# A change to a kernel

A Trainium2 kernel in Tile for eight cores. Each change is traced through the code before it is run; then its result is given, and at the end why.

## The inputs

From the reference program:

~~~python
D_MODEL = 1024
BATCH = 1
SEQ = 512
DEPTH = 1
CTX_LEN = 256
GRID_W = 64
D_SSD = 1024
SSD_HEAD_DIM = 64
SSD_HEADS = D_SSD // SSD_HEAD_DIM
SSD_GROUPS = 4
SSD_HPG = SSD_HEADS // SSD_GROUPS
SSD_STATE = 128
SSD_CONV = 5
SSD_CHUNK = 128
D_CONV = 1024
SC_WIDTH = 3
D_MIX = D_SSD + D_CONV
XBC_DIM = D_SSD + 2 * SSD_GROUPS * SSD_STATE
IN_COLS = D_SSD + XBC_DIM + 2 * SSD_HEADS + 3 * D_CONV
PEER_HEADS = 8
PEER_N_KEYS = 128
PEER_N_EXPERTS = PEER_N_KEYS * PEER_N_KEYS
PEER_TOPK = 16
PEER_QUERY_DIM = 256
PEER_HALF = PEER_QUERY_DIM // 2
PEER_BLOCK = 128
N_MOD = 6
EPS = 1e-6
kernel_name = "hymba_ssd_shortconv_peer_prefix_block"
_drawn_inputs = setup_float32
def setup_float32(seed: int = 0) -> dict:
    key = jax.random.key(0)
    ks = jax.random.split(key, 24)
    nrm = lambda k, shape, s: jax.random.normal(k, shape, jnp.float32) * s
    gain = lambda k, n: 1.0 + nrm(k, (DEPTH, n), 0.05)
    u = jax.random.uniform(ks[10], (DEPTH, 2, SSD_HEADS), jnp.float32)
    dt0 = jnp.exp(u * (np.log(0.1) - np.log(0.001)) + np.log(0.001)).astype(jnp.float32)
    dt_bias = dt0 + jnp.log(-jnp.expm1(-dt0))
    a_log = jnp.log(jax.random.uniform(ks[11], (DEPTH, 2, SSD_HEADS), jnp.float32, 1.0, 16.0))
    return {
        'x': nrm(ks[0], (BATCH, SEQ, D_MODEL), 1.0),
        'c': nrm(ks[1], (BATCH, D_MODEL), 1.0),
        'ctx': nrm(ks[2], (BATCH, CTX_LEN, D_MODEL), 1.0),
        'c_ctx': nrm(ks[3], (D_MODEL,), 1.0),
        'w_ada': nrm(ks[4], (DEPTH, D_MODEL, N_MOD * D_MODEL), 0.5 * D_MODEL ** -0.5),
        'b_ada': nrm(ks[5], (DEPTH, N_MOD * D_MODEL), 0.02),
        'g_pre_mix': gain(ks[6], D_MODEL),
        'g_post_mix': gain(ks[7], D_MODEL),
        'g_pre_ffn': gain(ks[8], D_MODEL),
        'g_post_ffn': gain(ks[9], D_MODEL),
        'w_in': nrm(ks[12], (DEPTH, D_MODEL, IN_COLS), D_MODEL ** -0.5),
        'ssd_conv_w': nrm(ks[13], (DEPTH, SSD_CONV, XBC_DIM), SSD_CONV ** -0.5),
        'ssd_conv_b': nrm(ks[14], (DEPTH, XBC_DIM), 0.02),
        'ssd_dt_bias': dt_bias,
        'ssd_a_log': a_log,
        'ssd_d': 1.0 + nrm(ks[15], (DEPTH, SSD_HEADS), 0.1),
        'ssd_norm_g': gain(ks[16], D_SSD),
        'sc_conv_w': nrm(ks[17], (DEPTH, SC_WIDTH, D_CONV), SC_WIDTH ** -0.5),
        'sc_norm_g': gain(ks[18], D_CONV),
        'w_out': nrm(ks[19], (DEPTH, D_MIX, D_MODEL), D_MIX ** -0.5),
        'peer_w_q': nrm(ks[20], (DEPTH, D_MODEL, PEER_HEADS * PEER_QUERY_DIM), D_MODEL ** -0.5),
        'peer_keys': nrm(ks[21], (DEPTH, PEER_HEADS, 2, PEER_N_KEYS, PEER_HALF), PEER_HALF ** -0.5),
        'peer_u': nrm(ks[22], (DEPTH, PEER_N_EXPERTS, D_MODEL), D_MODEL ** -0.5),
        'peer_v': nrm(ks[23], (DEPTH, PEER_N_EXPERTS, D_MODEL), D_MODEL ** -0.5),
    }
def setup_float32(seed=0):
    import zlib
    import numpy as np
    out = dict(_drawn_inputs(seed))
    spreads = {}
    factors = {'g_post_ffn': 3.797}
    for name, (base, spread) in spreads.items():
        noise = np.random.default_rng([zlib.crc32(name.encode()), seed]).standard_normal(out[name].shape)
        drawn = base * np.exp(spread * noise) if base else spread * noise
        out[name] = __import__('jax').numpy.asarray(drawn.astype(out[name].dtype))
    for name, factor in factors.items():
        out[name] = (out[name] * factor).astype(out[name].dtype)
    return out
def setup_inputs():
    return {k: jnp.asarray(v).astype(jnp.bfloat16) for k, v in setup_float32(0).items()}
~~~

## The kernel

This version passes the check below. Parts that the changes do not touch are left out, as marked.

~~~python
import concourse.bass as bass
from concourse import mybir
DBG = None
F32 = mybir.dt.float32
F16 = mybir.dt.float16
BF = mybir.dt.bfloat16
U16 = mybir.dt.uint16
AF = mybir.ActivationFunctionType
OP = mybir.AluOpType
AX = mybir.AxisListType
GROUPS = [list(range(8))]
EPS = 1e-6
NEG = -3.0e38
LNEXP = "natural_log_exp_and_others"
def input_shard_spec():
    e = ("core_a", "core_b", "hbm")
    return {
        "peer_w_q": (None, None, e),
        "peer_keys": (None, e, None, None, None),
        "peer_u": (None, e, None),
        "peer_v": (None, e, None),
    }
def kernel(tc, ins, outs):
    nc = tc.nc
    V, S, P, T, Y = nc.vector, nc.scalar, nc.gpsimd, nc.tensor, nc.sync
    ds = bass.ds
    pid = nc.partition_id()
    def dump(name, ap, shape=None):
        if DBG is None:
            return
        t = nc.dram_tensor("dbg_" + name, list(ap.shape), ap.dtype)
        DBG["dbg_" + name] = 1
        Y.dma_start(out=t[:], in_=ap)
    def tt(out, a, b, op, e=V):
        return e.tensor_tensor(out=out, in0=a, in1=b, op=op)
    def ts(out, a, s1, op0, s2=None, op1=None, e=V, **k):
        if op1 is None:
            return e.tensor_scalar(out=out, in0=a, scalar1=s1, scalar2=None, op0=op0, **k)
        return e.tensor_scalar(out=out, in0=a, scalar1=s1, scalar2=s2, op0=op0, op1=op1, **k)
    def stt(out, a, s, b, op0, op1, **k):
        return V.scalar_tensor_tensor(out=out, in0=a, scalar=s, in1=b, op0=op0, op1=op1, **k)
    def act(out, a, f, **k):
        return S.activation(out=out, in_=a, func=f, **k)
    def bc(ap, shape):
        return ap.broadcast_to(shape)
    def sync(a, b, why):
        tc.add_manual_dep(getattr(a, "ins", a), getattr(b, "ins", b).name,
                          mybir.DependencyInfo(mybir.DependencyClass.Sync, mybir.DependencyReason.DATA), reason=why)
    def settab(name):
        S.preload_act_table_set(name)
    actt = act
# ... lines 52 to 55 left out
    ET = mybir.EngineType
    with ExitStack() as st:
# ... lines 58 to 60 left out
        def K(shape, dt, name):
            return keep.tile(shape, dt, name=name)
        def PS(shape, dt, tag, bufs):
            return ps.tile(shape, dt, tag=tag, bufs=bufs, name=tag)
        mid = tc.sbuf_pool(name="mid", bufs=1)
        midp = mid.__enter__()
        def M(shape, dt, name, **k):
            return midp.tile(shape, dt, name=name, **k)
        bulk = []
        def ld(e, out, in_, depth=2, after=None):
            i = e.dma_start(out=out, in_=in_)
            if len(bulk) >= depth:
                sync(i, bulk[-depth], "load pacing")
            if after is not None:
                sync(i, after, "an exchange goes first")
            bulk.append(i)
        cc16 = M([16, 128], BF, "cc16")
        Y.dma_start(out=cc16[0:8, :], in_=ins["c"][0].rearrange("(k p) -> k p", p=128))
        S.dma_start(out=cc16[8:16, :], in_=ins["c_ctx"].rearrange("(k p) -> k p", p=128))
        settab(LNEXP)
        xb = M([128, 6, 1024], BF, "xb")
        Y.dma_start(out=xb[:, 2:4, :], in_=x[0, 256:512].rearrange("(t p) d -> p t d", p=128))
        Y.dma_start(out=xb[:, 0:2, :], in_=x[0, 0:256].rearrange("(t p) d -> p t d", p=128))
        wadaA = M([128, 8, 256], BF, "wadaA")
        Y.dma_start(out=wadaA[:], in_=w_ada[:, :, ds(pid * 256, 256)])
        bulk.append(Y.dma_start(out=xb[:, 4:6, :], in_=ctx[0].rearrange("(t p) d -> p t d", p=128)))
        idf = K([128, 128], F32, "idf")
        P.memset(idf[:], 0.0)
        P.affine_select(out=idf[:], in_=idf[:], pattern=[[-1, 128]], base=0, channel_multiplier=1,
                        compare_op=OP.not_equal, fill=1.0)
        vr = M([128, 128], BF, "vr")
        V.memset(vr[:], 0.0)
        eps = K([128, 1], F32, "eps")
# ... lines 94 to 99 left out
        V.tensor_copy(out=idb[:], in_=idf[:])
        idh = K([128, 128], F16, "idh")
        V.tensor_copy(out=idh[:], in_=idf[:])
# ... lines 103 to 105 left out
        P.dma_start(out=vr[0:5, :], in_=cw[:, ds(pid * 128, 128)])
        P.dma_start(out=vr[5:10, :], in_=cw[:, ds(hp * 128 + 1024, 128)])
        P.dma_start(out=vr[10:15, :], in_=cw[:, ds(hp * 128 + 1536, 128)])
        P.dma_start(out=vr[15:16, :], in_=cb_[:, ds(pid * 128, 128)])
        P.dma_start(out=vr[16:17, :], in_=cb_[:, ds(hp * 128 + 1024, 128)])
        P.dma_start(out=vr[17:18, :], in_=cb_[:, ds(hp * 128 + 1536, 128)])
        P.dma_start(out=vr[18:21, :], in_=ins["sc_conv_w"][0][:, ds(pid * 128, 128)])
        Y.dma_start(out=vr[24:32, :], in_=ins["g_pre_mix"].rearrange("o (k p) -> (o k) p", p=128))
        Y.dma_start(out=vr[40:88, :], in_=ins["b_ada"].rearrange("o (k p) -> (o k) p", p=128))
        win = M([128, 8, 7, 128], BF, "win")
        wdt = M([128, 8, 32], BF, "wdt")
        def ldseg(i, off, after=None):
            ld(Y, win[:, :, i, :], w_in[:, :, ds(off, 128)], 2, after)
        ldseg(1, pid * 128 + 1024)
        dtb = M([128, 2, 2], BF, "dtb")
        Y.dma_start(out=dtb[:], in_=ins["ssd_dt_bias"][0][:, ds(pid * 2, 2)].unsqueeze(0).broadcast_to([128, 2, 2]))
        alog = M([128, 2, 2], BF, "alog")
        Y.dma_start(out=alog[:], in_=ins["ssd_a_log"][0][:, ds(pid * 2, 2)].unsqueeze(0).broadcast_to([128, 2, 2]))
        dsk = M([128, 2], BF, "dsk")
        Y.dma_start(out=dsk[:], in_=ins["ssd_d"][:, ds(pid * 2, 2)].broadcast_to([128, 2]))
        pcT = PS([128, 16], BF, "B", 2)
        T.transpose(out=pcT[:], in_=cc16[:], identity=idb[0:16, 0:16])
        cx = M([128, 16], F32, "cx")
        V.tensor_copy(out=cx[:], in_=pcT[:])
# ... lines 130 to 132 left out
        V.reciprocal(out=ec[:], in_=ec[:])
# ... lines 134 to 137 left out
        V.tensor_copy(out=csil[:, 0:2, :], in_=pc2)
        tt(cres[:], pc2, csil[:, 0:2, :], OP.subtract)
        V.tensor_copy(out=csil[:, 2:4, :], in_=cres[:])
# ... lines 141 to 145 left out
        def squares(t):
            j1 = M([128, 1024], BF, "junkA", tag="T2", bufs=1)
            act(j1[:], xb[:, t, :], AF.Square, accum_out=ssx[:, t:t + 1])
            j2 = M([128, 1024], BF, "junkV", tag="T1", bufs=1)
            stt(j2[:], xb[:, t + 1, :], 1.0, xb[:, t + 1, :], OP.mult, OP.mult, accum_out=ssx[:, t + 1:t + 2])
        def scales(t):
            sl = slice(t, t + 2)
            actt(rx[:, sl], ssx[:, sl], AF.Ln, scale=1.0 / 1024, bias=eps[:])
            actt(rx[:, sl], rx[:, sl], AF.Exp, scale=-0.5)
            for a in (t, t + 1):
                ts(dr[:, a, 0, :], idh[:], rx[:, a:a + 1], OP.mult)
            V.tensor_copy(out=r16[:, sl], in_=rx[:, sl])
            tt(rl[:, sl], rx[:, sl], r16[:, sl], OP.subtract)
            for a in (t, t + 1):
                ts(dr[:, a, 1, :], idh[:], rl[:, a:a + 1], OP.mult)
        hT = M([128, 8, 768], F16, "hT")
        ptk = {}
        def trans(k, t0, dst, toff, first, last, zs=(0, 1)):
            for z in zs:
                for t in (t0, t0 + 1):
                    T.matmul(out=dst[:, t - toff, :], lhsT=xb[:, t, 128 * k:128 * k + 128], rhs=dr[:, t, z, :],
                             start=(first and z == 0 and t == t0), stop=(last and z == 1 and t == t0 + 1),
                             skip_group_check=True)
        def ada_mm(w, nb, tag="B", bufs=2):
            pm = PS([128, nb, 4], F32, tag, bufs)
            for j in range(nb):
                for k in range(8):
                    T.matmul(out=pm[:, j, :], lhsT=w[:, k, 128 * j:128 * j + 128], rhs=csil[:, :, k],
                             start=(k == 0), stop=(k == 7))
            return pm
        def ada_ag(pm, nb, name, stream):
            tmp = M([128, nb, 2], F32, name + "t")
            V.tensor_copy(out=tmp[:], in_=pm[:, :, 2:4])
            snd = M([128, nb, 2], F32, name)
            ev = tt(snd[:], pm[:, :, 0:2], tmp[:], OP.add)
            rcv = M([128, 8, nb * 2], F32, name + "r")
            with tc.collective(replica_groups=GROUPS, shared_outs=[rcv[:]], sems=1, stream=stream) as c:
                inc = c.remote_dma_broadcast_einops(rcv[:], snd[:].rearrange("p a b -> p (a b)"), remote_sem=c.sems[0],
                                                    repeat="R p f -> S p R f")
                c.wait_inc(c.sems[0], inc, acquire=[rcv[:]])
            return rcv[:].rearrange("p r (j c) -> p (r j) c", c=2), ev
        for k, tg in enumerate(("A", "A", "A", "C", "U", "S")):
# ... lines 188 to 202 left out
        ldseg(6, pid * 128 + 5152)
        ldseg(4, pid * 128 + 3104)
        ldseg(0, pid * 128)
        wadaB = M([128, 8, 512], BF, "wadaB")
        for h in range(2):
            ld(Y, wadaB[:, :, 256 * h:256 * h + 256], w_ada[:, :, ds(pid * 512 + 2048 + 256 * h, 256)], 2)
        vr2 = M([40, 128], BF, "vr2")
        for i, nm in enumerate(("g_pre_ffn", "ssd_norm_g", "sc_norm_g", "g_post_mix", "g_post_ffn")):
            Y.dma_start(out=vr2[8 * i:8 * i + 8, :], in_=ins[nm].rearrange("o (k p) -> (o k) p", p=128))
        kn = M([128, 2, 128], BF, "kn")
        ld(Y, kn[:], ins["peer_keys"][0].rearrange("h o n d -> n (h o) d"), 2)
        xo = M([64, 1024], BF, "xo")
        Y.dma_start(out=xo[:], in_=x[0, ds(pid * 64, 64), :])
        wq = K([128, 8, 256], BF, "wq")
        ld(Y, wq[:], ins["peer_w_q"][0].rearrange("(k p) n -> p k n", p=128), 2)
        wo = M([128, 16, 1024], BF, "wo")
        wov = ins["w_out"][0].rearrange("(s p) n -> p s n", p=128)
        uT = K([128, 16, 8, 128], BF, "uT")
        uraw = uT[:].rearrange("p i k e -> p i (k e)")
        uv = ins["peer_u"][0].rearrange("(i p) d -> p i d", p=128)
        for i in (4, 5, 6, 7, 0, 1, 2, 3):
            ld(Y, wo[:, 2 * i:2 * i + 2, :], wov[:, 2 * i:2 * i + 2, :], 2)
        def ldu(i, after=None):
            ld(Y, uraw[:, 2 * i:2 * i + 2, :], uv[:, 2 * i:2 * i + 2, :], 2, after)
        for i in range(6):
# ... lines 228 to 235 left out
        T.transpose(out=pvr[:], in_=vr[:], identity=idb[:])
        vec = K([128, 128], F32, "vec")
        V.tensor_copy(out=vec[:, 0:88], in_=pvr[:, 0:88])
# ... lines 239 to 248 left out
        tt(shA[:], modA[:, 0:8, :], bc(bc2[:, 0:8], [128, 8, 2]), OP.add)
        def hevac(k, sl, src, c):
            if k % 2 == 0:
                act(hT[:, k, sl], src, AF.Identity, scale=gsA[:, k, c:c + 1], bias=shA[:, k, c:c + 1])
            else:
                ts(hT[:, k, sl], src, gsA[:, k, c:c + 1], OP.mult, shA[:, k, c:c + 1], OP.add)
        for k in range(8):
            hevac(k, slice(0, 512), ptk[k][:].rearrange("p a b -> p (a b)"), 0)
        def tri(name, op, sgn, dt):
            t = M([128, 128], dt, name)
            P.affine_select(out=t[:], in_=ones[:], pattern=[[-sgn, 128]], base=0, channel_multiplier=sgn,
                            compare_op=op, fill=0.0)
            return t
# ... lines 262 to 266 left out
        def mkdiag(js):
            for j in js:
                c_ = j if j < 15 else j + 3
                ts(diag[:, j, :], idb[:], vec[:, c_:c_ + 1], OP.mult)
# ... lines 271 to 284 left out
        def ctx_trans(k):
            pt = PS([128, 2, 2, 128], F32, "B", 2)
            for a in range(2):
                trans(k + a, 4, pt[:, a], 4, a == 0, a == 1)
            for a in range(2):
                hevac(k + a, slice(512, 768), pt[:, a].rearrange("p a b -> p (a b)"), 1)
        def proj(seg, lat):
            pp = PS([128, 512 if lat else 256], F32, "A", 3)
            for k in range(8):
                T.matmul(out=pp[:], lhsT=win[:, k, seg, :], rhs=hT[:, k, 0:512] if lat else hT[:, k, 512:768],
                         start=(k == 0), stop=(k == 7))
            return pp
        raws, rawcs = {}, {}
        def rawlat(seg):
            raws[seg] = raw = M([128, 8, 68], F16, f"raw{seg}")
            P.memset(raw[:, :, 0:2], 0.0)
            P.memset(raw[:, :, 66:68], 0.0)
            pp = proj(seg, True)
            act(raw[:, :, 2:66], pp[:].rearrange("p (r t) -> p r t", r=8), AF.Identity)
        def rawctx(seg):
            rawcs[seg] = rawc = M([128, 260], F16, f"rawc{seg}")
            P.memset(rawc[:, 0:2], 0.0)
            P.memset(rawc[:, 258:260], 0.0)
            ppc = proj(seg, False)
            V.tensor_copy(out=rawc[:, 2:258], in_=ppc[:])
# ... lines 310 to 336 left out
        V.tensor_copy(out=ah[:], in_=a4f)
# ... lines 338 to 343 left out
        def decay1(d, h):
            pEs[d, h] = pE = PS([128, 4, 128], F32, "CU"[h], 1)
            for c in range(4):
                j = 4 * c + 2 * d + h
                T.matmul(out=pE[:, c, :], lhsT=bc(ah[:, j:j + 1], [128, 128]), rhs=tr16[d][0][:],
                         start=(c == 0), stop=False, skip_group_check=True)
                T.matmul(out=pE[:, c, :], lhsT=bc(al[:, j:j + 1], [128, 128]), rhs=tr16[d][1][:],
                         start=False, stop=(c == 3), skip_group_check=True)
            Eds[d, h] = Ee = M([128, 512], F16, f"Ee{d}{h}")
            actt(Ee[:], pE[:].rearrange("p c l -> p (c l)"), AF.Exp)
        def decay2(d, h):
            pE = pEs[d, h]
            T.matmul(out=pE[:], lhsT=idb[:], rhs=bc(mk[d][:].unsqueeze(1), [128, 4, 128]), start=False, stop=True,
                     skip_group_check=True)
            L = M([128, 4, 128], F16, f"L{d}{h}")
            for c in range(4):
                j = 4 * c + 2 * d + h
                actt(L[:, c, :], pE[:, c, :], AF.Exp, bias=ncs[:, d, j:j + 1])
            Lds[d, h] = L
# ... lines 363 to 391 left out
        V.tensor_copy(out=gc[:], in_=pgc[:])
# ... lines 393 to 395 left out
        T.transpose(out=pvr2[:], in_=vr2[:], identity=idb[0:40, 0:40])
        V.tensor_copy(out=vec[:, 88:128], in_=pvr2[:])
# ... lines 398 to 401 left out
        V.tensor_copy(out=kT[:], in_=pk[:])
# ... lines 403 to 406 left out
        V.tensor_copy(out=xoT[:], in_=pxo[:])
# ... lines 408 to 410 left out
        gb = M([128, 512], F32, "gb", tag="T4", bufs=1)
        scT = M([128, 512], F16, "scT")
        yallA = M([128, 8, 64], F16, "yallA")
        yallB = M([128, 8, 64], F16, "yallB")
        def a2a(dst, src, stream):
            with tc.collective(replica_groups=GROUPS, shared_outs=[dst], sems=1, stream=stream) as c:
                inc = c.remote_dma_broadcast_einops(dst, src, remote_sem=c.sems[0], rearrange="R p S f -> S p R f")
                c.wait_inc(c.sems[0], inc, acquire=[dst])
        settab("silu_and_others")
        cT = {}
# ... lines 421 to 433 left out
        zs = M([128, 512], F32, "zs")
# ... lines 435 to 458 left out
        S.copy(out=cb16[:], in_=pcb[:])
        py = PS([128, 512], F32, "S", 1)
        T.matmul(out=py[:], lhsT=diag[:, 18, :], rhs=xsT[:, 0:512], start=True, stop=False, skip_group_check=True)
# ... lines 462 to 470 left out
        def gate_x(d, h):
            Mx = M([128, 512], F16, f"Mx{d}{h}")
            tt(Mx[:], cb16[:], Lds[d, h][:].rearrange("p c l -> p (c l)"), OP.mult)
            Mxs[d, h] = Mx
        def ydiag(d, h):
            for c in range(4):
                sl = slice(128 * c, 128 * c + 128)
                T.matmul(out=py[64 * h:64 * h + 64, sl], lhsT=xdt[:, c, d, h, :], rhs=Mxs[d, h][:, sl], start=False,
                         stop=False, skip_group_check=True)
        def yinter(d, h, c, last=False):
            sl = slice(128 * c, 128 * c + 128)
            T.matmul(out=py[64 * h:64 * h + 64, sl], lhsT=hen[:, d, c, 64 * h:64 * h + 64], rhs=Css[d, h][:, sl],
                     start=False, stop=last, skip_group_check=True)
        def states(i):
            pSs[i] = pS = PS([128, 2, 128], F32, "BABAA"[i], 2 if "BABAA"[i] == "B" else 3)
            for d, sq in ((0, fseq), (1, bseq)):
                t = sq[i]
                T.matmul(out=pS[:, d, :], lhsT=btok[:, t, :], rhs=xw[:, t, d].rearrange("p h f -> p (h f)"),
                         start=True, stop=True)
        def step(i):
            pS = pSs[i]
            for d, sq in ((0, fseq), (1, bseq)):
                if i == 0:
                    V.tensor_copy(out=hst[:, d], in_=pS[:, d])
                    continue
                for h in range(2):
                    hs = slice(64 * h, 64 * h + 64)
                    stt(hst[:, d, hs], hst[:, d, hs], edv[:, 2, sq[i], d, h:h + 1], pS[:, d, hs], OP.mult, OP.add)
                act(hen[:, d, sq[i + 1], :], hst[:, d, :], AF.Identity)
# ... lines 500 to 508 left out
        psc = PS([128, 512], F32, "U", 1)
# ... lines 510 to 522 left out
            for h in range(2):
                yinter(d, h, c)
        ydiag(1, 0)
        for d, c in ((0, 2), (1, 1)):
            for h in range(2):
                yinter(d, h, c)
        tt(scT[:], psc[:], gb[:], OP.mult)
        a2a(yallB[:], scT[:].rearrange("p (s f) -> p s f", s=8), "s0")
        ydiag(1, 1)
        for d, c in ((0, 3), (1, 0)):
            for h in range(2):
                yinter(d, h, c, d == 1 and h == 1)
        yg = M([128, 512], F16, "yg")
        evY = tt(yg[:], py[:], zs[:], OP.mult)
        a2a(yallA[:], yg[:].rearrange("p (s f) -> p s f", s=8), "s2")
        settab(LNEXP)
        dump("hT", hT[:])
        dump("xsT", xsT[:])
        dump("BT", BT[:])
        dump("CT", CT[:])
        dump("yg", yg[:])
        dump("scT", scT[:])
        pus = {}
        def ub(i, tag):
            pus[i] = pu = PS([128, 8, 128], BF, tag, {"A": 3, "U": 1, "C": 1, "B": 2}[tag])
            for k in range(8):
                T.transpose(out=pu[:, k, :], in_=uT[:, i, k, :], identity=idb[:])
        def ue(i, e):
            if e == "D":
                return V.tensor_copy(out=uT[:, i], in_=pus[i][:])
            return S.copy(out=uT[:, i], in_=pus[i][:])
        ysq = M([128, 2, 8, 64], BF, "ysq")
        Rr = M([128, 7, 64], F32, "Rr")
        yn = M([128, 16, 64], F16, "yn")
        yscA = M([128, 8, 64], F32, "yscA", tag="T3", bufs=1)
        yscB = M([128, 8, 64], F32, "yscB", tag="T4", bufs=1)
        pmix = [PS([128, 4, 64], F32, "S", 1), PS([128, 4, 64], F32, "C", 1)]
        blk = [128, 8, 64]
        def over(ap):
            return bc(ap.unsqueeze(2), blk)
        def mix(order, first=-1, last=-1, bs=range(8)):
            for s in order:
                for b in bs:
                    T.matmul(out=pmix[b // 4][:, b % 4, :], lhsT=wo[:, s, 128 * b:128 * b + 128], rhs=yn[:, s, :],
                             start=(s == first and b % 4 == 0), stop=(s == last and b % 4 == 3), skip_group_check=True)
        def inv_rms(j, src, lhs, n):
            pm = PS([128, n, 64], F32, "B", 2)
            for i, s_ in enumerate(src):
                T.matmul(out=pm[:], lhsT=lhs, rhs=s_, start=(i == 0), stop=(i == len(src) - 1))
            return pm
        def inv_rms2(j, pm, n):
            sl = Rr[:, j:j + n, :]
            actt(sl, pm[:], AF.Ln, bias=eps[:])
            actt(sl, sl, AF.Exp, scale=-0.5)
        ub(0, "A")
        ub(1, "A")
        tt(yscB[:], yallB[:], over(vec[:, 104:112]), OP.mult)
        act(ysq[:, 1], yallB[:], AF.Square)
        pmb = inv_rms(4, [ysq[:, 1, j:j + 1, :] for j in range(8)], onb[:, 1, :], 1)
        inv_rms2(4, pmb, 1)
        mB = M([128, 32], F32, "mB")
        tt(mB[:], modB[:, :, 0], bada[:, 16:48], OP.add)
        s2 = M([128, 8], F32, "s2")
        stt(s2[:], mB[:, 16:24], 1.0, vec[:, 88:96], OP.add, OP.mult)
        gg = M([128, 2, 8], F32, "gg")
        tt(gg[:, 0, :], mB[:, 0:8], vec[:, 112:120], OP.mult)
        tt(gg[:, 1, :], mB[:, 24:32], vec[:, 120:128], OP.mult)
        pr32 = K([32, 32], F32, "pr32")
        tt(pr32[:, 0:16], idf[0:32, 0:16], idf[0:32, 16:32], OP.add, e=P)
        P.tensor_copy(out=pr32[:, 16:32], in_=pr32[:, 0:16])
        P.tensor_scalar(out=pr32[:], in0=pr32[:], scalar1=1.0 / 1024.0, scalar2=None, op0=OP.mult)
        ggs = M([128, 8], F16, "ggs")
        V.tensor_copy(out=ggs[:], in_=gg[:, 1, :])
        evY = tt(yn[:, 8:16, :], yscB[:], bc(Rr[:, 4:5, :], blk), OP.mult)
        for i in range(6, 8):
            ldu(i, evY if i == 6 else None)
        ub(2, "A")
        ub(3, "U")
        gt1 = K([128, 512], F32, "gt1")
        pg = PS([128, 512], F32, "B", 2)
        for b in range(4):
# ... lines 604 to 607 left out
        mix(range(8, 12), first=8)
# ... lines 609 to 629 left out
        hblk = [128, 4, 64]
        def overh(ap, h):
            return bc(ap[:, hb[h]].unsqueeze(2), hblk)
        act(sqx[:, 0, 0:4], pmix[0][:], AF.Square)
# ... lines 634 to 640 left out
        ub(6, "A")
        ub(7, "U")
        ub(8, "C")
        tt(mg[:], mg[:], bc(Rr[:, 5:6, :], blk), OP.mult)
        for h in range(2):
            tt(x1[:, hb[h]], mg[:, hb[h]], xoT[:, hb[h]], OP.add)
        ue(5, "A")
        for h in range(2):
            act(sqx[:, 1, hb[h]], x1[:, hb[h]], AF.Square)
        xs2 = M([128, 8, 64], F32, "xs2", tag="T2", bufs=1)
        tt(xs2[:], x1[:], over(s2[:]), OP.mult)
        ub(9, "A")
        pm2 = inv_rms(6, [sqx[:, 1, b:b + 1, :] for b in range(8)], onb[:, 1, :], 1)
        inv_rms2(6, pm2, 1)
        ue(7, "D")
        ue(8, "D")
        h2f = M([128, 8, 64], F32, "h2f")
        h2s = K([128, 8, 64], F16, "h2s")
        h2l = K([128, 8, 64], F16, "h2l")
        for h in range(2):
            tt(xs2[:, hb[h]], xs2[:, hb[h]], bc(Rr[:, 6:7, :], hblk), OP.mult)
            tt(h2s[:, hb[h]], xs2[:, hb[h]], overh(mB[:, 8:16], h), OP.add)
        ue(6, "A")
        ue(9, "A")
        ub(10, "U")
        ub(11, "C")
        ub(12, "A")
        ub(13, "B")
        ub(14, "B")
        ub(15, "A")
        ue(10, "D")
        ue(11, "A")
        ue(12, "D")
        tt(h2f[:], xs2[:], over(mB[:, 8:16]), OP.add)
        tt(h2l[:], h2f[:], h2s[:], OP.subtract)
        ue(13, "A")
        ue(14, "D")
        evU = ue(15, "D")
        mid.__exit__(None, None, None)
        late = st.enter_context(tc.sbuf_pool(name="late", bufs=1, reuse_waits="tile"))
        def Lt(shape, dt, name, **k):
            return late.tile(shape, dt, name=name, **k)
        h2a = Lt([128, 8, 8, 64], F16, "h2a")
        h2b = Lt([128, 8, 8, 64], F16, "h2b", tag="X8", bufs=2)
        pieces = [(z, dst[:, :, h], src[:, h]) for z, dst, src in ((0, h2a, h2s), (1, h2b, h2l)) for h in hb]
        with tc.collective(replica_groups=GROUPS, shared_outs=[h2a[:], h2b[:]], sems=4, stream="s0") as c:
            incs = []
            for j, (z, dst, src) in enumerate(pieces):
# ... lines 689 to 691 left out
            for j, (z, dst, src) in enumerate(pieces):
                c.wait_inc(c.sems[j], incs[j], acquire=[dst])
        io16 = Lt([128, 128, 16], BF, "io16")
        P.iota(out=io16[:], pattern=[[1, 128], [0, 16]], base=0, channel_multiplier=0, allow_small_or_imprecise_dtypes=True)
        ior = Lt([128, 16, 4], BF, "ior")
        P.iota(out=ior[:], pattern=[[1, 16], [0, 4]], base=0, channel_multiplier=0, allow_small_or_imprecise_dtypes=True)
        settab("gelu_apprx_tanh_and_others")
        vt = Lt([128, 16, 1024], BF, "vt")
        vv = ins["peer_v"][0].rearrange("(i p) d -> p i d", p=128)
        for q in range(8):
            ld(Y, vt[:, 2 * q:2 * q + 2, :], vv[:, 2 * q:2 * q + 2, :], 1, evU if q == 0 else None)
        xt1 = Lt([64, 8, 128], F32, "xt1")
        for h in range(2):
            pxt = PS([64, 4, 128], F32, "SU"[h], 1)
            for b in range(4):
                T.transpose(out=pxt[:, b, :], in_=x1[:, 4 * h + b, :], identity=idf[:])
            if h == 0:
                V.tensor_copy(out=xt1[:, 0:4], in_=pxt[:])
            else:
                S.copy(out=xt1[:, 4:8], in_=pxt[:])
        xf = Lt([32, 4, 512], F32, "xf")
        GF = Lt([32, 512], F32, "GF")
        for h in range(2):
            Y.dma_start(out=GF[16 * h:16 * h + 16, :], in_=gt1[64 * h:64 * h + 16, :])
            for ch in range(4):
                Y.dma_start(out=xf[16 * h:16 * h + 16, ch, :],
                            in_=xt1[16 * ch:16 * ch + 16, 4 * h:4 * h + 4, :].rearrange("t b f -> t (b f)"))
        qh = Lt([128, 2, 512], F16, "qh")
        ql = Lt([128, 2, 512], F16, "ql")
        sv = Lt([128, 4, 2, 16], F32, "sv")
        si = Lt([128, 4, 2, 16], U16, "si")
        pqs = {}
        def queries(g, o, z, ks=range(8)):
            if z == 0 and ks[0] == 0:
                pqs[g, o] = PS([128, 256], F32, "A", 3)
            for k in ks:
                T.matmul(out=pqs[g, o][:], lhsT=wq[:, k, 128 * o:128 * o + 128], rhs=(h2a, h2b)[z][:, 4 * g:4 * g + 4, k, :],
                         start=(z == 0 and k == 0), stop=(z == 1 and k == 7))
        def qsplit(g, o):
            sl = slice(256 * g, 256 * g + 256)
            act(qh[:, o, sl], pqs[g, o][:], AF.Identity)
            tt(ql[:, o, sl], pqs[g, o][:], qh[:, o, sl], OP.subtract)
        psss = {}
        def scores(g):
            psss[g] = pss = PS([128, 2, 2, 128], F32, "B", 2)
            for o in range(2):
                for a in range(2):
                    t = 2 * g + a
                    for z, qq in ((0, qh), (1, ql)):
                        T.matmul(out=pss[:, a, o, :], lhsT=qq[:, o, 128 * t:128 * t + 128], rhs=kT[:, o, :],
                                 start=(z == 0), stop=(z == 1))
        def top(g, a, o):
            q = 2 * g + a
            s_ = psss[g][:, a, o, :]
            w_ = Lt([128, 128], F32, "s2w", bufs=2)
            V.max(out=sv[:, q, o, 0:8], in_=s_)
            V.max_index(out=si[:, q, o, 0:8], in_max=sv[:, q, o, 0:8], in_values=s_)
            V.match_replace(out=w_[:], in_to_replace=sv[:, q, o, 0:8], in_values=s_, imm_value=NEG)
            V.max(out=sv[:, q, o, 8:16], in_=w_[:])
            V.max_index(out=si[:, q, o, 8:16], in_max=sv[:, q, o, 8:16], in_values=w_[:])
        ga = Lt([128, 16, 512], BF, "ga")
        def acts(i, between=()):
            pa = PS([128, 8, 64], F32, "A", 3)
            for k in range(8):
                if k == 4:
                    for b_ in between:
                        b_()
                T.matmul(out=pa[:], lhsT=uT[:, i, k, :], rhs=h2a[:, :, k, :], start=(k == 0), stop=(k == 7))
            actt(ga[:, i, :], pa[:].rearrange("p r f -> p (r f)"), AF.Gelu_apprx_tanh)
        for ks in (range(0, 4), range(4, 8)):
            for g, o in ((0, 0), (0, 1), (1, 0)):
                queries(g, o, 0, ks)
        for o in range(2):
            queries(0, o, 1)
            qsplit(0, o)
        queries(1, 0, 1)
        scores(0)
        queries(1, 1, 0)
        queries(1, 1, 1)
        top(0, 0, 0)
        qsplit(1, 0)
        top(0, 0, 1)
# ... lines 774 to 806 left out
        V.tensor_copy(out=cf[:], in_=ci[:])
        ab = Lt([128, 2, 64], F32, "ab")
        V.tensor_copy(out=ab[:], in_=cab[:])
# ... lines 810 to 815 left out
        ijv = ij[:].rearrange("p z k q -> p z q k")
        def qk(ap):
            return ap.rearrange("p (q k) -> p q k", q=4)
        stt(tq[:, 0, :], cf[:], -65.0, m2[:], OP.add, OP.mult)
# ... lines 820 to 825 left out
        V.tensor_copy(out=sib[:].rearrange("p z r q -> p q z r"), in_=si[:])
# ... lines 827 to 840 left out
        V.reciprocal(out=ce[:, 1, :], in_=ce[:, 1, :])
# ... lines 842 to 844 left out
        V.reduce_sum(out=zz[:], in_=ce4, axis=AX.X)
        V.reciprocal(out=zz[:], in_=zz[:])
# ... lines 847 to 856 left out
        pTb = Lt([128, 3, 64], BF, "pTb")
        with tc.collective(replica_groups=GROUPS, shared_outs=[pTb[:]], sems=1, stream="s0") as c:
            inc = c.remote_dma_broadcast_einops(pTb[:], pks[:], remote_sem=c.sems[0], rearrange="R p S z f -> S (R p) z f")
            c.wait_inc(c.sems[0], inc, acquire=[pTb[:]])
        dump("pT", pTb[:])
        NCH = 4
        TC = 64 // NCH
        ohs, grvs, Ws, pps, rsds = {}, {}, {}, {}, {}
        def onehots(ch):
            oa = Lt([128, 128, TC], BF, "oa", bufs=2)
            ob = Lt([128, 128, TC], BF, "ob", bufs=2)
            sh = [128, 128, TC]
            def col(z):
                return bc(pTb[:, z, TC * ch:TC * ch + TC].unsqueeze(1), sh)
            tt(ob[:], col(1), io16[:], OP.is_equal)
            tt(oa[:], col(0), io16[:], OP.is_equal)
            tt(oa[:], oa[:], col(2), OP.mult)
            ohs[ch] = (oa, ob)
        gsds = {}
        def gquad(ch, n):
            oa, ob = ohs[ch]
            if n == 0:
                gsds[ch] = Lt([128, 8, 16, TC], BF, "gsd", tag="X4", bufs=2)
            t0 = 4 * n
            pG = PS([128, 4, 8, 16], F32, "B", 2)
            for tq_ in range(4):
                T.matmul(out=pG[:, tq_].rearrange("p s i -> p (s i)"), lhsT=ob[:, :, t0 + tq_], rhs=oa[:, :, t0 + tq_],
                         start=True, stop=True)
            S.copy(out=gsds[ch][:, :, :, t0:t0 + 4].rearrange("p s i t -> p t s i"), in_=pG[:])
        def gsend(ch):
            gsd = gsds[ch]
            grv = Lt([128, 8, 16, TC], BF, "grv", bufs=3)
            with tc.collective(replica_groups=GROUPS, shared_outs=[grv[:]], sems=1, stream="s0") as c:
                inc = c.remote_dma_broadcast_einops(grv[:].rearrange("p s i t -> p s (i t)"),
                                                    gsd[:].rearrange("p s i t -> p s (i t)"), remote_sem=c.sems[0],
                                                    rearrange="R p S f -> S p R f")
                c.wait_inc(c.sems[0], inc, acquire=[grv[:]])
            grvs[ch] = grv
        gav = ga[:].rearrange("p i (r f) -> p i r f", r=8)
        def weigh(ch, parts=1):
            Ws[ch] = W = Lt([128, 16, 8, TC], BF, "W", bufs=2)
            gr = grvs[ch][:].rearrange("p r i t -> p i r t")
            n = 16 // parts
            for i0 in range(0, 16, n):
                sl = slice(i0, i0 + n)
                tt(W[:, sl], gav[:, sl, :, ch * TC:ch * TC + TC], gr[:, sl], OP.mult)
        def values(ch, hf, between=()):
            if hf == 0:
                pps[ch] = Lt([128, 1024], BF, "pp", bufs=2)
            W, pp = Ws[ch], pps[ch]
            po = PS([128, 512], F32, "CU"[hf], 1)
            for i in range(16):
                if i % 4 == 2 and i // 4 < len(between):
                    between[i // 4]()
                T.matmul(out=po[:], lhsT=W[:, i].rearrange("p r t -> p (r t)"), rhs=vt[:, i, 512 * hf:512 * hf + 512],
                         start=(i == 0), stop=(i == 15))
            V.tensor_copy(out=pp[:, 512 * hf:512 * hf + 256], in_=po[:, 0:256])
            S.copy(out=pp[:, 512 * hf + 256:512 * hf + 512], in_=po[:, 256:512])
        def gather(ch):
            pp = pps[ch]
            rsds[ch] = rsd = Lt([32, 512], BF, "rsd", bufs=2)
            with tc.collective(replica_groups=GROUPS, shared_outs=[rsd[:]], shared_ins=[pp[:]], sems=1, stream="s1") as c:
                inc = 0
                for hf in range(2):
                    inc += c.remote_dma_broadcast_einops(
                        rsd[16 * hf:16 * hf + 16, :], pp[:, 512 * hf:512 * hf + 512],
                        remote_sem=c.sems[0], reduce="R (S t) f -> S t f", op=OP.add)
                c.wait_inc(c.sems[0], inc, acquire=[rsd[:]], acquire_for_writing=[pp[:]])
        fins = {}
        def final1(ch):
            rsd = rsds[ch]
            jk = Lt([32, 512], BF, "jkf", bufs=2)
            sq = Lt([32, 1], F32, "sqf", bufs=2)
            act(jk[:], rsd[:], AF.Square, accum_out=sq[:])
            of = Lt([32, 512], F32, "of", bufs=2)
            tt(of[:], rsd[:], GF[:], OP.mult)
            fins[ch] = of, sq
        def final2(ch):
            of, sq = fins[ch]
            pr3 = PS([32, 1], F32, "S", 1)
            T.matmul(out=pr3[:], lhsT=pr32[:], rhs=sq[:], start=True, stop=True)
            r3 = Lt([32, 1], F32, "r3", bufs=2)
            actt(r3[:], pr3[:], AF.Ln, bias=eps[0:32])
            actt(r3[:], r3[:], AF.Exp, scale=-0.5)
            ob16 = Lt([32, 512], BF, "ob16", bufs=2)
            stt(ob16[:], of[:], r3[:], xf[:, ch, :], OP.mult, OP.add)
            fin = Lt([32, 8, 512], BF, "fin", tag="X8", bufs=2)
            with tc.collective(replica_groups=GROUPS, shared_outs=[fin[:]], sems=1, stream="s2") as c:
                inc = c.remote_dma_broadcast_einops(fin[:], ob16[:], remote_sem=c.sems[0], repeat="R p f -> S p R f")
                c.wait_inc(c.sems[0], inc, acquire=[fin[:]])
            ov = outs[0][0].rearrange("(r c t) (h f) -> c h t r f", r=8, c=NCH, h=2)
            for h in range(2):
                (Y if h == 0 or ch < 3 else S).dma_start(out=ov[ch, h], in_=fin[16 * h:16 * h + 16])
        def quads(ch):
            return [lambda n=n: gquad(ch, n) for n in range(4)]
        acts(11)
        acts(12)
        onehots(0)
        acts(13)
        gquad(0, 0)
        gquad(0, 1)
        onehots(1)
        acts(14, [lambda: gquad(0, 2), lambda: gquad(0, 3)])
        gsend(0)
        acts(15, [lambda: gquad(1, 0), lambda: gquad(1, 1)])
        onehots(2)
        weigh(0, 2)
        values(0, 0, quads(1)[2:])
        gsend(1)
        onehots(3)
        weigh(1)
        settab(LNEXP)
        values(0, 1, quads(2))
        gsend(2)
        gather(0)
        values(1, 0, quads(3))
        gsend(3)
        weigh(2)
        values(1, 1)
        gather(1)
        values(2, 0)
        final1(0)
        weigh(3)
        values(2, 1, [lambda: None, lambda: final2(0)])
        gather(2)
        values(3, 0)
        final1(1)
        values(3, 1, [lambda: None, lambda: final2(1)])
        gather(3)
        final1(2)
        final2(2)
        final1(3)
        final2(3)
~~~

## The check

Each version is built for the chip and then run in the instruction-level simulator with its race detector on. The run must end, and the outputs must be finite and agree with the reference within bounds. A version can fail by a data race, a semaphore race, a deadlock, NaN or inf, wrong values, a read of memory that it has not written, or a refusal by the build. The simulator fills memory that was never written with NaN and refuses most reads of bytes that still belong to an earlier tile. Tile gives a tile its slot at its first write; tiles of one tag take their slots in the order in which the code first writes them, while other ready work may be reordered; a deadlock over slots is found when the kernel is built.

## Change 1, to the kernel above

~~~diff
--- before.py
+++ after.py
@@ -535,7 +535,7 @@
         yg = M([128, 512], F16, "yg")
         evY = tt(yg[:], py[:], zs[:], OP.mult)
         a2a(yallA[:], yg[:].rearrange("p (s f) -> p s f", s=8), "s2")
-        settab(LNEXP)
+        settab("abs_reciprocal_sqrt_and_small")
         dump("hT", hT[:])
         dump("xsT", xsT[:])
         dump("BT", BT[:])
@@ -544,7 +544,7 @@
         dump("scT", scT[:])
         pus = {}
         def ub(i, tag):
-            pus[i] = pu = PS([128, 8, 128], BF, tag, {"A": 3, "U": 1, "C": 1, "B": 2}[tag])
+            pus[i] = pu = PS([128, 8, 128], BF, tag, {"A": 3, "U": 1, "C": 1, "B": 2, "S": 1}[tag])
             for k in range(8):
                 T.transpose(out=pu[:, k, :], in_=uT[:, i, k, :], identity=idb[:])
         def ue(i, e):
@@ -571,9 +571,7 @@
                 T.matmul(out=pm[:], lhsT=lhs, rhs=s_, start=(i == 0), stop=(i == len(src) - 1))
             return pm
         def inv_rms2(j, pm, n):
-            sl = Rr[:, j:j + n, :]
-            actt(sl, pm[:], AF.Ln, bias=eps[:])
-            actt(sl, sl, AF.Exp, scale=-0.5)
+            act(Rr[:, j:j + n, :], pm[:], AF.Abs_reciprocal_sqrt, bias=eps[:])
         ub(0, "A")
         ub(1, "A")
         tt(yscB[:], yallB[:], over(vec[:, 104:112]), OP.mult)
@@ -587,10 +585,14 @@
         gg = M([128, 2, 8], F32, "gg")
         tt(gg[:, 0, :], mB[:, 0:8], vec[:, 112:120], OP.mult)
         tt(gg[:, 1, :], mB[:, 24:32], vec[:, 120:128], OP.mult)
-        pr32 = K([32, 32], F32, "pr32")
-        tt(pr32[:, 0:16], idf[0:32, 0:16], idf[0:32, 16:32], OP.add, e=P)
-        P.tensor_copy(out=pr32[:, 16:32], in_=pr32[:, 0:16])
-        P.tensor_scalar(out=pr32[:], in0=pr32[:], scalar1=1.0 / 1024.0, scalar2=None, op0=OP.mult)
+        s16 = K([128, 16], F32, "s16")
+        V.reduce_sum(out=s16[:], in_=idf[:].rearrange("p (r t) -> p t r", r=8), axis=AX.X)
+        pr64 = K([64, 4, 16], F32, "pr64")
+        P.tensor_scalar(out=pr64[:], in0=bc(s16[0:64].unsqueeze(1), [64, 4, 16]), scalar1=1.0 / 1024.0, scalar2=None, op0=OP.mult)
+        selq = K([128, 4, 4, 16], BF, "selq")
+        P.memset(selq[:], 0.0)
+        for q in range(4):
+            P.tensor_copy(out=selq[:, q, q, :], in_=s16[:])
         ggs = M([128, 8], F16, "ggs")
         V.tensor_copy(out=ggs[:], in_=gg[:, 1, :])
         evY = tt(yn[:, 8:16, :], yscB[:], bc(Rr[:, 4:5, :], blk), OP.mult)
@@ -650,6 +652,7 @@
         xs2 = M([128, 8, 64], F32, "xs2", tag="T2", bufs=1)
         tt(xs2[:], x1[:], over(s2[:]), OP.mult)
         ub(9, "A")
+        ub(10, "S")
         pm2 = inv_rms(6, [sqx[:, 1, b:b + 1, :] for b in range(8)], onb[:, 1, :], 1)
         inv_rms2(6, pm2, 1)
         ue(7, "D")
@@ -662,18 +665,17 @@
             tt(h2s[:, hb[h]], xs2[:, hb[h]], overh(mB[:, 8:16], h), OP.add)
         ue(6, "A")
         ue(9, "A")
-        ub(10, "U")
-        ub(11, "C")
-        ub(12, "A")
-        ub(13, "B")
+        ub(11, "U")
+        ub(12, "C")
+        ub(13, "A")
         ub(14, "B")
-        ub(15, "A")
+        ub(15, "B")
         ue(10, "D")
-        ue(11, "A")
-        ue(12, "D")
+        ue(13, "A")
+        ue(11, "D")
         tt(h2f[:], xs2[:], over(mB[:, 8:16]), OP.add)
         tt(h2l[:], h2f[:], h2s[:], OP.subtract)
-        ue(13, "A")
+        ue(12, "A")
         ue(14, "D")
         evU = ue(15, "D")
         mid.__exit__(None, None, None)
@@ -709,13 +711,13 @@
                 V.tensor_copy(out=xt1[:, 0:4], in_=pxt[:])
             else:
                 S.copy(out=xt1[:, 4:8], in_=pxt[:])
-        xf = Lt([32, 4, 512], F32, "xf")
-        GF = Lt([32, 512], F32, "GF")
-        for h in range(2):
-            Y.dma_start(out=GF[16 * h:16 * h + 16, :], in_=gt1[64 * h:64 * h + 16, :])
+        xf = Lt([64, 4, 256], F32, "xf")
+        GF = Lt([64, 256], F32, "GF")
+        for q in range(4):
+            Y.dma_start(out=GF[16 * q:16 * q + 16, :], in_=gt1[16 * q + 32 * (q // 2):16 * q + 32 * (q // 2) + 16, 256 * (q % 2):256 * (q % 2) + 256])
             for ch in range(4):
-                Y.dma_start(out=xf[16 * h:16 * h + 16, ch, :],
-                            in_=xt1[16 * ch:16 * ch + 16, 4 * h:4 * h + 4, :].rearrange("t b f -> t (b f)"))
+                Y.dma_start(out=xf[16 * q:16 * q + 16, ch, :],
+                            in_=xt1[16 * ch:16 * ch + 16, 2 * q:2 * q + 2, :].rearrange("t b f -> t (b f)"))
         qh = Lt([128, 2, 512], F16, "qh")
         ql = Lt([128, 2, 512], F16, "ql")
         sv = Lt([128, 4, 2, 16], F32, "sv")
@@ -761,10 +763,12 @@
         for ks in (range(0, 4), range(4, 8)):
             for g, o in ((0, 0), (0, 1), (1, 0)):
                 queries(g, o, 0, ks)
+        for g, o in ((0, 0), (0, 1), (1, 0)):
+            queries(g, o, 1, range(0, 4))
         for o in range(2):
-            queries(0, o, 1)
+            queries(0, o, 1, range(4, 8))
             qsplit(0, o)
-        queries(1, 0, 1)
+        queries(1, 0, 1, range(4, 8))
         scores(0)
         queries(1, 1, 0)
         queries(1, 1, 1)
@@ -862,16 +866,18 @@
         NCH = 4
         TC = 64 // NCH
         ohs, grvs, Ws, pps, rsds = {}, {}, {}, {}, {}
-        def onehots(ch):
-            oa = Lt([128, 128, TC], BF, "oa", bufs=2)
-            ob = Lt([128, 128, TC], BF, "ob", bufs=2)
+        def onehots(ch, parts=(0, 1)):
+            if 0 in parts:
+                ohs[ch] = (Lt([128, 128, TC], BF, "oa", bufs=2), Lt([128, 128, TC], BF, "ob", bufs=2))
+            oa, ob = ohs[ch]
             sh = [128, 128, TC]
             def col(z):
                 return bc(pTb[:, z, TC * ch:TC * ch + TC].unsqueeze(1), sh)
-            tt(ob[:], col(1), io16[:], OP.is_equal)
-            tt(oa[:], col(0), io16[:], OP.is_equal)
-            tt(oa[:], oa[:], col(2), OP.mult)
-            ohs[ch] = (oa, ob)
+            if 0 in parts:
+                tt(ob[:], col(1), io16[:], OP.is_equal)
+                tt(oa[:], col(0), io16[:], OP.is_equal)
+            if 1 in parts:
+                tt(oa[:], oa[:], col(2), OP.mult)
         gsds = {}
         def gquad(ch, n):
             oa, ob = ohs[ch]
@@ -912,41 +918,60 @@
                          start=(i == 0), stop=(i == 15))
             V.tensor_copy(out=pp[:, 512 * hf:512 * hf + 256], in_=po[:, 0:256])
             S.copy(out=pp[:, 512 * hf + 256:512 * hf + 512], in_=po[:, 256:512])
+        def vquarter(ch, q, tag, n, between=()):
+            po = PS([128, 256], F32, tag, n)
+            for i in range(16):
+                if i % 4 == 2 and i // 4 < len(between):
+                    between[i // 4]()
+                T.matmul(out=po[:], lhsT=Ws[ch][:, i].rearrange("p r t -> p (r t)"), rhs=vt[:, i, 256 * q:256 * q + 256],
+                         start=(i == 0), stop=(i == 15))
+            V.tensor_copy(out=pps[ch][:, 256 * q:256 * q + 256], in_=po[:])
         def gather(ch):
             pp = pps[ch]
-            rsds[ch] = rsd = Lt([32, 512], BF, "rsd", bufs=2)
+            rsds[ch] = rsd = Lt([64, 256], BF, "rsd", bufs=2)
             with tc.collective(replica_groups=GROUPS, shared_outs=[rsd[:]], shared_ins=[pp[:]], sems=1, stream="s1") as c:
-                inc = 0
-                for hf in range(2):
-                    inc += c.remote_dma_broadcast_einops(
-                        rsd[16 * hf:16 * hf + 16, :], pp[:, 512 * hf:512 * hf + 512],
-                        remote_sem=c.sems[0], reduce="R (S t) f -> S t f", op=OP.add)
+                inc = c.remote_dma_broadcast_einops(rsd[:], pp[:], remote_sem=c.sems[0],
+                                                    reduce="R (S t) (q f) -> S (q t) f", op=OP.add, sizes=dict(t=16, q=4))
                 c.wait_inc(c.sems[0], inc, acquire=[rsd[:]], acquire_for_writing=[pp[:]])
+        rv = Lt([128, 1024], BF, "rv")
+        pieces = {}
+        def spread(ch, q0, q1):
+            pp = pps[ch]
+            sl = slice(256 * q0, 256 * q1)
+            with tc.collective(replica_groups=GROUPS, shared_outs=[rv[:, sl]], sems=1, stream="s%d" % (0 if q0 != 2 else 1)) as c:
+                inc = c.remote_dma_broadcast_einops(rv[:, sl], pp[:, sl], remote_sem=c.sems[0],
+                                                    rearrange="R (S t) f -> S (R t) f", sizes=dict(t=16))
+                c.wait_inc(c.sems[0], inc, acquire=[rv[:, sl]])
+        def rsum(ch, q0, q1):
+            if q0 == 0:
+                rsds[ch] = PS([64, 256], F32, "C", 1)
+            for q in range(q0, q1):
+                T.matmul(out=rsds[ch][:], lhsT=selq[:, q].rearrange("p a t -> p (a t)"), rhs=rv[:, 256 * q:256 * q + 256],
+                         start=(q == 0), stop=(q == 3))
         fins = {}
         def final1(ch):
             rsd = rsds[ch]
-            jk = Lt([32, 512], BF, "jkf", bufs=2)
-            sq = Lt([32, 1], F32, "sqf", bufs=2)
+            jk = Lt([64, 256], BF, "jkf", bufs=2)
+            sq = Lt([64, 1], F32, "sqf", bufs=2)
             act(jk[:], rsd[:], AF.Square, accum_out=sq[:])
-            of = Lt([32, 512], F32, "of", bufs=2)
+            of = Lt([64, 256], F32, "of", bufs=2)
             tt(of[:], rsd[:], GF[:], OP.mult)
             fins[ch] = of, sq
         def final2(ch):
             of, sq = fins[ch]
-            pr3 = PS([32, 1], F32, "S", 1)
-            T.matmul(out=pr3[:], lhsT=pr32[:], rhs=sq[:], start=True, stop=True)
-            r3 = Lt([32, 1], F32, "r3", bufs=2)
-            actt(r3[:], pr3[:], AF.Ln, bias=eps[0:32])
-            actt(r3[:], r3[:], AF.Exp, scale=-0.5)
-            ob16 = Lt([32, 512], BF, "ob16", bufs=2)
+            pr3 = PS([64, 1], F32, "S", 1)
+            T.matmul(out=pr3[:], lhsT=pr64[:].rearrange("p a t -> p (a t)"), rhs=sq[:], start=True, stop=True)
+            r3 = Lt([64, 1], F32, "r3", bufs=2)
+            act(r3[:], pr3[:], AF.Abs_reciprocal_sqrt, bias=eps[0:64])
+            ob16 = Lt([64, 256], BF, "ob16", bufs=2)
             stt(ob16[:], of[:], r3[:], xf[:, ch, :], OP.mult, OP.add)
-            fin = Lt([32, 8, 512], BF, "fin", tag="X8", bufs=2)
+            fin = Lt([128, 4, 256], BF, "fin", bufs=2)
             with tc.collective(replica_groups=GROUPS, shared_outs=[fin[:]], sems=1, stream="s2") as c:
-                inc = c.remote_dma_broadcast_einops(fin[:], ob16[:], remote_sem=c.sems[0], repeat="R p f -> S p R f")
+                inc = c.remote_dma_broadcast_einops(fin[:], ob16[:], remote_sem=c.sems[0], repeat="R (q t) f -> S (R t) q f",
+                                                    sizes=dict(q=4))
                 c.wait_inc(c.sems[0], inc, acquire=[fin[:]])
-            ov = outs[0][0].rearrange("(r c t) (h f) -> c h t r f", r=8, c=NCH, h=2)
-            for h in range(2):
-                (Y if h == 0 or ch < 3 else S).dma_start(out=ov[ch, h], in_=fin[16 * h:16 * h + 16])
+            ov = outs[0][0].rearrange("(r c t) d -> c r t d", r=8, c=NCH)
+            Y.dma_start(out=ov[ch], in_=fin[:].rearrange("(r t) q f -> r t (q f)", r=8))
         def quads(ch):
             return [lambda n=n: gquad(ch, n) for n in range(4)]
         acts(11)
@@ -959,13 +984,14 @@
         acts(14, [lambda: gquad(0, 2), lambda: gquad(0, 3)])
         gsend(0)
         acts(15, [lambda: gquad(1, 0), lambda: gquad(1, 1)])
-        onehots(2)
+        onehots(2, (0,))
         weigh(0, 2)
+        onehots(2, (1,))
         values(0, 0, quads(1)[2:])
         gsend(1)
         onehots(3)
         weigh(1)
-        settab(LNEXP)
+        settab("abs_reciprocal_sqrt_and_small")
         values(0, 1, quads(2))
         gsend(2)
         gather(0)
@@ -980,10 +1006,16 @@
         values(2, 1, [lambda: None, lambda: final2(0)])
         gather(2)
         values(3, 0)
+        spread(3, 0, 2)
         final1(1)
-        values(3, 1, [lambda: None, lambda: final2(1)])
-        gather(3)
+        vquarter(3, 2, "U", 1, [lambda: None, lambda: final2(1)])
+        spread(3, 2, 3)
+        vquarter(3, 3, "B", 2)
+        spread(3, 3, 4)
         final1(2)
         final2(2)
+        rsum(3, 0, 2)
+        rsum(3, 2, 3)
+        rsum(3, 3, 4)
         final1(3)
         final2(3)
~~~

### Trace

1. Hunks in order.
- The table set before the mixing tail becomes `abs_reciprocal_sqrt_and_small`.
- `ub` accepts tag S.
- `inv_rms2` becomes one Abs_reciprocal_sqrt.
- `pr32` is replaced by `s16` [128,16], `pr64` [64,4,16] and `selq` [128,4,4,16].
- `ub(10)` moves to S; 11 to 15 get U, C, A, B, B, and the `ue` order changes.
- `xf` and `GF` become 64 partitions by 256.
- The low-part queries are split by k.
- `onehots` gets two parts.
- `vquarter`, `spread`, `rsum`, `rv` are new; `gather`, `final1`, `final2` change shape; `fin` leaves tag X8.
- The second table name and the tail order change.

2. Tables. Does anything printed need Ln or Exp after the first new `settab`? `inv_rms2` no longer does, and `final2` uses Abs_reciprocal_sqrt too. The Square, Identity and copy operations remain, and the Trainium skill's ScalarE page says cheap functions sit in every set. Lines 827-840 run under the gelu set as before. The formula 1/sqrt(|m+eps|) equals exp(-0.5 ln(m+eps)) for m >= 0. The left-out lines 604-640 may contain more activations; they are not seen.

3. Selection matrices. `idf` viewed as `p t r` with r=8, summed over r, gives `s16[p,t]` = 1 where t = p mod 16. `pr64[p,a,t]` = that / 1024, a 64x64 lhsT, so `pr3[m]` sums the four partitions with m mod 16: 4 x 256 = 1024 features. This is the full row mean. `selq[:, q, q, :]` is set after the memset; other blocks stay 0. The broadcast input has a zero step on the free side only, and GpSimd touches only SBUF here. All three have writers before their reads.

4. PSUM in the transposes. Could `ub(10, "S")` wait on something behind it? S holds `pmix[0]`, whose readers (`act(sqx[:, 0, 0:4], pmix[0][:]...)` and the unseen mg lines) stand before it and need no later PE work that is printed. `ue(10, "D")` frees S before `pxt`. U: `ue(7)` precedes `ub(11)`. C: `ue(8)` precedes `ub(12)`. A: `ue(6)`, `ue(9)` precede `ub(13)`. B: `pm2`, then 14 and 15, two slots. Tiles 10 and 11 of uT come from `ldu(5)`, within `range(6)`. All of 10 to 15 are evacuated once, and `evU` is still `ue(15)`.

5. `GF`. q=0 reads gt1 rows 0-15, columns 0:256; q=1 rows 16-31, columns 256:512; q=2 rows 64-79; q=3 rows 80-95. The old code read only rows 0-15 and 64-79. Are rows 16-31 written with the same values? `pg` is [128,512] and its matmuls at 604-607 are left out, so this stays undecided; the 64-row halves imply a broadcast over 64 rows. `xf` takes blocks 2q, 2q+1, i.e. features 256q to 256q+255, matching GF.

6. Queries. The groups (0,0), (0,1), (1,0) hold the three A slots. z=0 gives start at k=0; z=1 k 0..3 adds; k 4..7 follows with stop at k=7. Each `qsplit` follows its own k=7. `queries(1,1,0)` takes a slot freed by `qsplit(0,0)`, already written in the code.

7. `onehots(2,(0,))` first-writes the slots of chunk 0, whose last readers are `gquad(0,2)` and `gquad(0,3)` inside `acts(14)`. The multiplication comes before the first `gquad(2,·)` in `values(0,1,...)`.

8. Chunk 3. `values(3,0)` creates `pps[3]` and writes columns 0:512; `spread(3,0,2)` sends these. `vquarter(3,2)` writes 512:768, `vquarter(3,3)` 768:1024, each followed by its spread. Receiving core S gets `rv[16R+t]` = core R's `pp[16S+t]`, as the old reduce selected. The three destinations are disjoint and never rewritten, so no peer write meets an earlier read of `rv`. pp 3 has no later writer, so the missing `shared_ins` leaves no reuse; its slot came from pp 1, covered by `acquire_for_writing` in `gather(1)`.

9. `rsum`. C is free once `values(3,0)` is evacuated. Matmuls q=0..3 write [64,256] F32 = 1 KiB in one bank, start only at q=0, stop at q=3; the other blocks add zeros. `final1(3)` reads PSUM with ACT and with one PSUM input on VectorE, legal; Tile serializes the two engines on a bank. `acquire=[rv[:, sl]]` covers each slice read.

10. Other tags. U: `vquarter(3,2)` after `values(2,1)`. B: after chunk 3's quads. S: `pr3` once per chunk. Streams: from `gather(0)` on, s1 carries gather 0-2 then one spread, the same order on every core. Each gather and spread has its own `sems=1` and waits for its own `inc`.

11. Space. The late pool loses xf 4096, GF 1024, rsd 1024, jkf 1024, of 2048, ob16 1024 = 10240 bytes and gains fin 4096 and rv 2048. It shrinks by 4096. keep gains 64+256+512-128 = 704 bytes; the total there cannot be formed.

12. `gather`. rsd[16q+t, f] receives pp[16S+t, 256q+f], summed over R; equal to GF's and xf's layout. The printed einops expression, with `sizes`, and the two operands decide how it is cut into transfers.

13. `fin`. `"R (q t) f -> S (R t) q f"` puts token 16R+t at that partition with 4x256 features. `ov[ch]` is [r,t,1024], token 64r+16ch+t, and the source `fin[:].rearrange("(r t) q f -> r t (q f)", r=8)` has matching shape. Does the source step partitions in its second dim? Yes: dims are 16 rows, 1 row, 1 element. The Trainium skill's DMA page warns that a queue takes partitions from dim 0 only and would mis-address. Flat indexing gives the right tokens, and a lowering that cuts along r gives it too; the printed lines do not show which occurs. This is the one hazard left open.

14. Weighing. Layouts, tag rotation, accumulation and writers agree throughout. The riskiest new access is the partition-split store of `fin`; its shapes match `ov[ch]`, though the lowering is unseen. If it goes wrong, wrong output values are the likely form, with `GF` rows as a second source. The riskiest new synchronisation, peers writing `rv`, is closed by `c.wait_inc(c.sems[0], inc, acquire=[rv[:, sl]])`. A pass is the likelier forecast.

Verdict before the run: it passes the check (chance of passing: 66 in 100).

### Result

The version read memory that it had not written, or went out of bounds.

~~~text
concourse.bass_interp.WorkerFailure: Worker process crashed during simulation: 1 (exit code 1), 2 (exit code 1), 4 (exit code 1), 5 (exit code 1), 6 (exit code 1), 7 (exit code 1), 8 (exit code 1)
Worker 1 raised ValueError: fin_2097: access pattern [[16384, 8], [1, 16384]] at element offset 0, with 2-byte elements, spans bytes [0, 32768) of each partition, counted from the tensor's first byte there, but the tensor's bytes there are [0, 2048). On trn2 a run past the end does not wrap into the next partition: it lands on whatever is allocated after the tensor in the same one. Keep the access inside the tensor, or allocate one tensor that covers the whole range
(The other workers' errors are in this exception's `raised`, and on stderr.)
~~~

## Trying a fix

Step 13 left this hazard open. Worker 1's [[16384, 8], [1, 16384]] is its 8 r steps of 16 rows, with t, q and f merged: 32768 bytes against fin's row of 1024 elements, 2048 bytes. Here each r gets its own 16-partition store; DRAM's r and t cannot merge.

~~~diff
--- before.py
+++ after.py
@@ -972,5 +972,6 @@
                 c.wait_inc(c.sems[0], inc, acquire=[fin[:]])
             ov = outs[0][0].rearrange("(r c t) d -> c r t d", r=8, c=NCH)
-            Y.dma_start(out=ov[ch], in_=fin[:].rearrange("(r t) q f -> r t (q f)", r=8))
+            for r in range(8):
+                Y.dma_start(out=ov[ch, r], in_=fin[16 * r:16 * r + 16].rearrange("t q f -> t (q f)"))
         def quads(ch):
             return [lambda n=n: gquad(ch, n) for n in range(4)]
~~~

Each store now has 16 partitions in dim 0 and 1024 contiguous elements in each, inside fin's row, and writes tokens 64r+16ch+t. Eight stores replace one per chunk; tile space is unchanged and Tile tracks every reader of fin. A second fault could lie behind the first: gt1 rows 16-31 and 80-95 rest on left-out lines, and rv, rsum and the reshaped fin pushes have not been compared with the reference. These keep the chance below certainty. Chance of passing: 85 in 100.

The patched version passed the check.

The pass confirms that the store of `fin` was the fault, and no second one shows in the simulator; the patched version was not run on a chip. The patch cures it: each store covers 16 partitions in dim 0 and stays inside a row. It gives up the change's single store, so four become 32.

## Why change 1 failed

The rule that decides comes from the Trainium skill's DMA and SBUF pages: only dim 0 chooses partitions, and a run past the end of a tensor's row does not wrap into the next partition. Before the change, `in_=fin[16 * h:16 * h + 16]` kept its 16 partitions as dim 0, with r along the free axis, so no later dim stepped a partition.

On a chip (not run), the DMA page says such an access builds, runs and reads whatever lies after the tensor, so the output would be wrong.

The trace in hindsight. Step 13 went wrong. It reached the exact place, gave the strides and cited the dim-0 rule, then left it open because "Flat indexing gives the right tokens" and "the printed lines do not show which occurs". The page it cited already rejects the flat reading; no unseen lowering was needed. Its "This is the one hazard left open" was also wrong on its own terms, since step 5 had left the rows of `gt1` undecided.

Step 14 inherited the error: it set the `ov[ch]` shape match against the risk, forecast a pass, and expected wrong values, if anything, where the simulator refuses the access.

Step 5's doubt about `gt1` rows 16-31 and 80-95 is in lines the repair leaves alone, and the patched version passes in the simulator. The space sums in step 11 recount correctly.

To carry over. When a DMA's SBUF operand is rearranged so that the partition axis is spread over more than dim 0, write out its step and count per dim: a later dim that steps a whole row runs along the same partition (a destination walked through a DGE shape register is exempt), so compare that run with the tensor's bytes per partition.
